# A change to a kernel

A Trainium2 kernel in raw Bass. Each change is traced through the code before it is run; then its result is given, and at the end why.

## The inputs

From the reference program:

~~~python
D_MODEL = 1024
BATCH = 1
SEQ = 256
DEPTH = 2
GRID_W = 64
CTX_LEN = 256
HEAD_DIM = 64
N_BRANCH = 4
BRANCH_W = 256
A_WIDTH = 256
NA_HEADS = 4
NA_WIN_R = 8
NA_WIN_C = 16
GQA_Q_HEADS = 4
GQA_KV_HEADS = 2
GQA_GROUP = GQA_Q_HEADS // GQA_KV_HEADS
Q_BLOCK = 128
ROPE_THETA = 10000.0
RWKV_HEADS = 4
RW = RWKV_HEADS * HEAD_DIM
LORA_W = 64
LORA_A = 64
LORA_G = 128
RW_SHIFT = 3 * RW + LORA_W + LORA_A
D_FF = 2816
NORM_EPS = 1e-6
LN_X_EPS = 64e-5
COLS_A = 3 * A_WIDTH
COLS_NA = 3 * NA_HEADS * HEAD_DIM
COLS_GQA = (GQA_Q_HEADS + 2 * GQA_KV_HEADS) * HEAD_DIM
COLS_RW = RW_SHIFT + LORA_G
D_IN = COLS_A + COLS_NA + COLS_GQA + COLS_RW
kernel_name = 'hybrid_parallel_dit_block'
_drawn_inputs = setup_inputs
def setup_inputs(seed: int = 0) -> dict:
    key = jax.random.key(seed)
    ks = iter(jax.random.split(key, 40))
    L = DEPTH
    D = D_MODEL
    def nrm(shape, scale):
        return jax.random.normal(next(ks), shape, jnp.float32) * scale
    def unif(shape, lo, hi):
        return jax.random.uniform(next(ks), shape, jnp.float32, lo, hi)
    return {
        'x': nrm((BATCH, SEQ, D), 1.0),
        'c': nrm((BATCH, D), 1.0),
        'ctx': nrm((BATCH, CTX_LEN, D), 1.0),
        'c_ctx': nrm((D,), 1.0),
        'ada_w': nrm((L, D, 6 * D), 0.5 * D ** -0.5),
        'ada_b': nrm((L, 6 * D), 0.02),
        'norm_mix_pre': 1.0 + nrm((L, D), 0.02),
        'norm_mix_post': 1.0 + nrm((L, D), 0.02),
        'norm_ffn_pre': 1.0 + nrm((L, D), 0.02),
        'norm_ffn_post': 1.0 + nrm((L, D), 0.02),
        'w_in': nrm((L, D, D_IN), D ** -0.5),
        'conv_a': nrm((L, 3, A_WIDTH), 3 ** -0.5),
        'na_bias': nrm((L, NA_HEADS, 2 * NA_WIN_R - 1, 2 * NA_WIN_C - 1), 0.1),
        'q_norm': 1.0 + nrm((L, HEAD_DIM), 0.02),
        'k_norm': 1.0 + nrm((L, HEAD_DIM), 0.02),
        'rw_mu': unif((L, 2, RW_SHIFT), 0.0, 1.0),
        'rw_w0': unif((L, 2, RW), -6.5, -1.5),
        'rw_w2': nrm((L, 2, LORA_W, RW), 0.1 * LORA_W ** -0.5),
        'rw_a0': nrm((L, 2, RW), 0.1),
        'rw_a2': nrm((L, 2, LORA_A, RW), 0.5 * LORA_A ** -0.5),
        'rw_kk': 0.85 + nrm((L, RW), 0.05),
        'rw_ka': 1.0 + nrm((L, RW), 0.05),
        'rw_rk': nrm((L, RWKV_HEADS, HEAD_DIM), 0.1),
        'rw_g2': nrm((L, LORA_G, RW), LORA_G ** -0.5),
        'rw_ln_w': 1.0 + nrm((L, RW), 0.02),
        'rw_ln_b': nrm((L, RW), 0.02),
        'w_branch': nrm((L, N_BRANCH, BRANCH_W, D), BRANCH_W ** -0.5),
        'w_gate': nrm((L, D, N_BRANCH * D), D ** -0.5),
        'b_gate': nrm((L, N_BRANCH * D), 0.02),
        'w_o': nrm((L, D, D), D ** -0.5),
        'ffn_up': nrm((L, D, 2 * D_FF), D ** -0.5),
        'ffn_conv': nrm((L, 3, 2 * D_FF), 3 ** -0.5),
        'ffn_down': nrm((L, D_FF, D), D_FF ** -0.5),
    }
def setup_inputs(seed=0):
    import zlib
    import numpy as np
    out = dict(_drawn_inputs(seed))
    spreads = {}
    factors = {'norm_mix_pre': 3.723,
     'norm_mix_post': 6.622,
     'norm_ffn_pre': 4.966,
     'norm_ffn_post': 6.781,
     'na_bias': 57.782,
     'q_norm': 33.364,
     'k_norm': 28.719,
     'rw_w2': 57.715,
     'rw_a0': 8.0,
     'rw_kk': 30.665,
     'rw_ka': 4.247,
     'rw_ln_w': 64.0,
     'rw_ln_b': 64.0,
     'b_gate': 8.0}
    for name, (base, spread) in spreads.items():
        noise = np.random.default_rng([zlib.crc32(name.encode()), seed]).standard_normal(out[name].shape)
        drawn = base * np.exp(spread * noise) if base else spread * noise
        out[name] = jnp.asarray(drawn.astype(out[name].dtype))
    for name, factor in factors.items():
        out[name] = (out[name] * factor).astype(out[name].dtype)
    return out
~~~

## The kernel

This version passes the check below. Parts that the changes do not touch are left out, as marked.

~~~python
from contextlib import ExitStack
import numpy as np
import concourse.bass as bass
from concourse import mybir
F32 = mybir.dt.float32
F32R = mybir.dt.float32r
ALU = mybir.AluOpType
ACT = mybir.ActivationFunctionType
AX = mybir.AxisListType.X
P = 128
LAYERS = 2
DM = 1024
KT = DM // P
CTX = 256
LAT = 256
T = CTX + LAT
GRID_W = 64
WIN_R, WIN_C = 8, 16
ZT = 24
DFF = 2816
FT = DFF // P
HD = 64
HEADS = 4
CH = 64
# ... lines 25 to 27 left out
EPS = 1e-6
# ... lines 29 to 37 left out
Z_R, Z_K, Z_V, Z_LORA, Z_G = 16, 18, 20, 22, 23
Z_ORDER = [12, 13, 14, 15] + list(range(12)) + list(range(16, 24))
GATE_EARLY, GATE_ORDER = (0, 1), (2, 0, 1, 3)
# ... lines 41 to 75 left out
RING = 3
SLOT_N = 256
SPLIT = 3
ABREAST = 5
FIRST = 6
FIRST_SLOTS = 4
# ... lines 82 to 87 stand in the diff
    c = np.zeros((P, NCON), np.float32)
    def put(name, a):
        c[:, CON[name]:CON[name] + a.shape[1]] = a
    put("ident", np.eye(P))
    put("ones", np.ones((P, P)))
    put("heads", (p[:, None] // HD == p[None, :] // HD).astype(np.float32))
    sw = np.zeros((P, P))
    ev = np.arange(0, P, 2)
# ... lines 96 to 108 left out
    row, col = (tok // GRID_W).astype(np.float32), (tok % GRID_W).astype(np.float32)
# ... lines 110 to 119 left out
def attention_units(l):
    tiles = range(4) if l == 0 else range(2, 4)
# ... lines 122 to 126 left out
    jobs = []
# ... lines 128 to 146 left out
    before = [("att", 0, i) for i in (4, 10, 16, 22, 28)] + chunks(0) \
        + [("gap", 0, 1)] * 2 + [("gap", 0, 2)] * 2 + [("end", 0, 0)] * 3
    after = [("gap", 1, 0), ("att", 1, 4)] + chunks(1) + [("gap", 1, 1)] * 2 + [("gap", 1, 2)] * 2
    for blocks, points in ((MOD_BEFORE, before), (MOD_AFTER, after)):
        jobs = modulation_jobs(blocks)
# ... lines 152 to 156 left out
FILL = fill_plan()
# ... lines 158 to 171 left out
def job_list():
    jobs = []
    for l in range(LAYERS):
# ... lines 175 to 220 left out
        if l in FUSED:
            jobs += [("sum", l, q) for q in (1, 2, 3, 0)] + FILL.get(("gap", l, 1), []) + FILL.get(("gap", l, 2), [])
        else:
            jobs += [("ss", l, 1)] + FILL.get(("gap", l, 1), [])
# ... lines 225 to 232 stand in the diff
PAIRED = {"LM1", "LM2", "ln", "sx", "sy", "xv", "u0", "ta", "at", "cu", "y1", "y23"}
def bank_plan():
    place, release, needs = {}, {}, {}
# ... lines 236 to 257 left out
def blocks_of(job):
    k, l = job[:2]
    if k == "mod":
        if (l, job[2]) in MOD_FIRST or job[1:] in MOD_GAP:
# ... lines 262 to 266 left out
        return [(("gate", l, job[2] // 2, job[3]), job[2] % 2)]
    if k == "wo":
        return [(("w_o", l, job[2] // 2), job[2] % 2)]
    if k == "up":
# ... lines 271 to 276 stand in the diff
    for job in JOB:
        if job == ("ss", 1, 0):
            for t in Z_ORDER[:SPLIT]:
                slots.setdefault(("w_in", 1, t // 2), len(slots))
        for raw, half in blocks_of(job):
            slots.setdefault(raw, len(slots))
            last_job[raw] = job
            if half is not None:
# ... lines 285 to 287 left out
SLOT, LAST_JOB, HALF, HALF_JOB = streams_of_weights()
HALVES = list(HALF)
def half_plan():
# ... lines 291 to 295 left out
    for m in range(len(HALVES)):
        if m < FIRST:
            k = m
        elif m in extra:
            k = extra[m]
        else:
            k, turn = turn % SPLIT, turn + 1
        slots.append(k)
        olds.append(owner.get(k))
        owner[k] = m
    return slots, olds
# ... lines 307 to 312 stand in the diff
def up_split(l, n):
    u = half_no(("up", l, 0, 0))
# ... lines 315 to 321 stand in the diff
        def sb(name, shape):
            return ctx.enter_context(nc.sbuf_tensor(name, shape, F32))
        def sem(name):
            return ctx.enter_context(nc.semaphore(name))
        con = sb("con", [P, NCON])
        vec = sb("vec", [P, LAYERS * NVEC])
        bm = sb("bm", [P, HEADS, 6, GRID_W])
        ring = sb("ring", [P, RING, KT, SLOT_N])
        cvec = sb("cvec", [P, KT, 2])
        mod = sb("mod", [P, LAYERS, 48, 2])
        amod = sb("amod", [P, 4, 8, 2])
# ... lines 333 to 340 left out
        stat = sb("stat", [P, 3, 4])
        cpad = sb("cpad", [P, KT, STRIP])
        mrow = sb("mrow", [P, 2, SLOT_N])
        ps = ctx.enter_context(nc.psum_tensor("ps", [P, NBANK, 512], F32))
# ... lines 345 to 349 left out
        def at(name, kb, shape, dtype=F32):
            return nc.alloc_sbuf_tensor_at(name, [P] + shape, dtype, offset=base + 1024 * kb)
        X = at("X", 0, [KT, T])
        YB = at("YB", 16, [KT, T])
        Z = at("Z", 32, [ZT, T])
# ... lines 355 to 370 left out
        H2 = at("H2", 100, [2, KT, T], F32R)
        UA = at("UA", 16, [2, 20, T], F32R)
        UB = at("UB", 156, [2, FT - 20, T], F32R)
        CU = at("CU", 96, [2, T])
        F = at("F", 100, [KT, T])
        SQF = at("SQF", 116, [KT, T])
        whi_at = [132, 136, 140, 112, 116, 120, 16, 20, 24]
        wlo_at = [144, 148, 152, 156, 160, 164, 156, 160, 164]
# ... lines 379 to 389 stand in the diff
            o = l * NVEC + VEC[name] + i
            return vec[:, o:o + n]
        Ef = E
        def view(f, o, *dims):
            n = int(np.prod(dims))
# ... lines 395 to 451 left out
        w_used = sem("w_used")
# ... lines 453 to 474 left out
        mm_done = sem("mm_done")
# ... lines 476 to 478 left out
        hi_done = sem("hi_done")
        lo_done = sem("lo_done")
# ... lines 481 to 498 left out
        u_lo = sem("u_lo")
# ... lines 500 to 505 left out
        h_ready = sem("h_ready")
        x_ready = sem("x_ready")
# ... lines 508 to 537 left out
        conv_half = sem("conv_half")
        silu_done = sem("silu_done")
        u_ready = sem("u_ready")
# ... lines 541 to 546 stand in the diff
            return ps[:, k:k + 2, :] if name[0] in PAIRED else ps[:, k, :]
        def even_blocks(v, z):
            if len(v.shape) == 2:
# ... lines 550 to 553 left out
        def filled(eng, name):
            eng.wait_ge(mm_done, done_at(name))
            return bank(name)
        def frees(name):
            return bank_free[RELEASE[name][0]]
        def emptied(eng, name):
            eng.wait_ge(frees(name), RELEASE[name][1])
# ... lines 561 to 584 left out
        def _(sp):
            def ada_first(n):
                o = MOD_FIRST_ORDER.index(n)
                if o >= FIRST_SLOTS:
                    sp.wait_ge(mm_done, done_at(("mod", 0, MOD_FIRST_ORDER[o - FIRST_SLOTS])))
# ... lines 590 to 593 left out
            sp.dma_start(con[:, 0:NCON_EARLY], a["const"][:, 0:NCON_EARLY]).then_inc(const_early, 16)
# ... lines 595 to 607 left out
            for n, name in enumerate(names):
                k, l = name[:2]
                if name == ("up", l, 0, 0):
                    sp.wait_ge(acc_lo, 8 * l + 8)
                    for g in range(4 * l, 4 * l + (4 if l in FUSED else 2)):
                        ada_gap(g)
                if name == ("up", l, 1, 0) and l not in FUSED:
                    for g in (4 * l + 2, 4 * l + 3):
                        sp.wait_ge(mm_done, done_at(("mod",) + MOD_GAP[g - 2]))
# ... lines 617 to 620 left out
                if n == FIRST // 2:
                    sp.dma_start(con[:, NCON_EARLY:NCON], a["const"][:, NCON_EARLY:NCON]).then_inc(const_in, 16)
                if n >= RING:
                    old = names[n - RING]
                    if (old, 0) in HALF:
                        sp.wait_ge(lo_done, max(HALF[(old, x)] for x in range(2) if (old, x) in HALF) + 1)
                    else:
                        sp.wait_ge(mm_done, done_at(LAST_JOB[old]))
                dst = ring[:, n % RING, :, :]
                if k == "ada":
                    src = a["ada_w"][l, :, name[2] * SLOT_N:(name[2] + 1) * SLOT_N]
                elif k == "w_in":
                    src = a["w_in"][l, :, name[2] * SLOT_N:(name[2] + 1) * SLOT_N]
                elif k == "gate":
                    o = name[3] * DM + name[2] * SLOT_N
                    src = a["w_gate"][l, :, o:o + SLOT_N]
                elif k == "w_o":
                    src = a["w_o"][l, :, name[2] * SLOT_N:(name[2] + 1) * SLOT_N]
# ... lines 639 to 649 stand in the diff
            def link(ins):
                links[0] += 1
                ins.then_inc(pool_chain, 1)
                pool.wait_ge(pool_chain, links[0])
            def load_small(l):
                nb = a["na_bias"]
                for h in range(HEADS):
                    for half in range(2):
                        src = bass.AP(nb.tensor,
                                      (l * HEADS + h) * BIAS_N + (5 - half) * BIAS_C + WIN_C - 1 - (GRID_W - 1),
                                      [[1, GRID_W], [BIAS_C, 6], [1, GRID_W]])
                        pool.dma_start(bm[half * HD:(half + 1) * HD, h, :, :], src).then_inc(small_in[l], 16)
            emptied(pool, ("modt", 0, 7))
            load_small(0)
            for l in range(LAYERS):
# ... lines 665 to 669 left out
                pool.wait_ge(h_ready, 16 * l + 8)
# ... lines 671 to 674 left out
                if l:
                    pool.dma_start(xsave[:, :].rearrange("(k p) t -> p k t", p=P), X[:, :, :]).then_inc(x_saved, 16)
# ... lines 677 to 756 left out
                pool.tensor_scalar(siglg[:, c0:c1], siglg[:, c0:c1], 1.0, 0.5, ALU.add, ALU.mult).then_inc(lg_done, 1)
# ... lines 758 to 766 left out
                for n, behind in enumerate(GATE_INPUT_BEHIND):
                    pool.wait_ge(mm_done, done_at((behind[0], l, 1) + behind[1:]))
                    part, k = n // 4, n % 4 * 2
# ... lines 770 to 791 left out
                if l in BRANCH_SPLIT:
                    for i in GATE_ORDER:
                        pool.wait_ge(mm_done, done_at(("br", l, KT - 1, i)))
                        pool.dma_start(X[:, 2 * i:2 * i + 2, c0:c1],
                                       a["xin"][2 * P * i:2 * P * i + 2 * P, c0:c1].rearrange("(k p) t -> p k t", p=P))\
                            .then_inc(x_back[i], 16)
                for j in range(FT):
# ... lines 799 to 808 stand in the diff
            def link(ins):
                links[0] += 1
                ins.then_inc(act_chain, 1)
                act.wait_ge(act_chain, links[0])
            def square(dst, src):
                act.activation(dst, src, ACT.Square).then_inc(sq_ready, 1)
            def norm_root(l, k):
                c0, c1 = cols(l) if k else (0, T)
                s = filled(act, ("ss", l, k))
                act.activation(rt[:, c0:c1], s[:, c0:c1], ACT.Ln, bias=eps[:, 0:1], scale=1.0 / DM)\
                   .then_inc(frees(("ss", l, k)), 1)
                emptied(act, ("ss", l, k))
                act.activation(rs[:, c0:c1], rt[:, c0:c1], ACT.Exp, scale=-0.5).then_inc(root_ready, 1)
            halves = [0]
            def split_until(n):
                while halves[0] < n:
                    m = halves[0]
                    raw, half = HALVES[m]
                    kn = FT % KT if raw[0] == "down" and raw[3] == 2 else KT
                    act.wait_ge(w_in_slot[SLOT[raw] % RING], 16 * (SLOT[raw] // RING + 1))
# ... lines 829 to 841 stand in the diff
                    if job[0] == "mod":
                        s = filled(act, job)
                        n = MOD_NO[job[1:]]
# ... lines 845 to 847 left out
                        act.activation(mrow[:, n % 2, :], s[:, 0:SLOT_N], ACT.Copy).then_inc(frees(job), 1)
            rows = [None, None]
            def norm_finish(l, k, src, dst):
# ... lines 851 to 853 left out
                ss = streams(l) if k else (0, 1)
                c0, c1 = cols(l) if k else (0, T)
                for i in range(KT + 1):
                    if i < KT:
                        act.wait_ge(h_half, 8 * no + i + 1)
                        for s in ss:
                            v = src[:, i, 256 * s:256 * s + 256]
                            ins = act.activation(v, v, ACT.Identity, bias=mod[:, l, shift + i, s:s + 1],
                                                 scale=amod[:, k, i, s:s + 1])
                        ins.then_inc(h_full, 1)
                    if i:
                        act.wait_ge(h_full, 8 * no + i)
                        act.activation(dst[:, 0, i - 1, c0:c1], src[:, i - 1, c0:c1], ACT.Copy).then_inc(h_hi, 1)
# ... lines 867 to 883 left out
            def first_high(i):
                act.wait_ge(h_full, i + 1)
                act.activation(HR[:, 0, i, :], Z[:, i, :], ACT.Copy).then_inc(h_hi, 1)
# ... lines 887 to 895 left out
            for l in range(LAYERS):
# ... lines 897 to 932 left out
                def shift_copy(d, n):
                    i, step = SHIFTS[n], 1 if d == 0 else -1
                    emptied(act, ("z", l, Z_R + i))
                    dst = [zr[d][:, 0, :], zr[d][:, 1, :], zk[d][:, 0, :], zk[d][:, 1, :],
                           vT[d][:, 0, :], vT[d][:, 1, :], lora[d]][i]
                    s0 = c0 // 256 if i < 2 else 0
                    src = Z[:, Z_R + i, :].rearrange("p (s t) -> p s t", s=2)[:, s0:, ::step]
                    act.activation(dst.rearrange("p (s t) -> p s t", s=2)[:, s0:], src, ACT.Copy,
                                   scale=omu[:, 7 * d + i:7 * d + i + 1]).then_inc(shift_half, 1)
# ... lines 942 to 953 left out
                def low_rank(d, p):
# ... lines 955 to 961 left out
                    act.activation(ksc[d][:, p, :], aa[d][:, p, :], ACT.Identity, bias=oka[:, p:p + 1],
                                   scale=hka[:, p:p + 1]).then_inc(kscale_done, 1)
# ... lines 964 to 1193 left out
                if l in FUSED:
# ... lines 1195 to 1197 left out
                    for j in range(KT):
# ... lines 1199 to 1207 left out
                        for x in streams(l):
                            ins = act.activation(OB[:, j, 256 * x:256 * x + 256], s[:, 256 * x:256 * x + 256], ACT.Copy,
                                                 scale=amod[:, 1, j, x:x + 1])
# ... lines 1211 to 1227 left out
                    for i in range(KT):
                        act.wait_ge(h_half, 8 * no + i + 1)
                        for x in streams(l):
                            v = OB[:, i, 256 * x:256 * x + 256]
                            ins = act.activation(v, v, ACT.Identity, bias=mod[:, l, 24 + i, x:x + 1],
                                                 scale=amod[:, 2, i, x:x + 1])
                        ins.then_inc(h_full, 1)
                        act.wait_ge(h_full, 8 * no + i + 1)
                        act.activation(H2[:, 0, i, c0:c1], OB[:, i, c0:c1], ACT.Copy).then_inc(h_hi, 1)
# ... lines 1237 to 1239 left out
                else:
                    act.preload_act_table_set(ROOT_TABLE)
                    for j in range(KT):
# ... lines 1243 to 1246 left out
                        act.activation(OB[:, j, c0:c1], s[:, c0:c1], ACT.Copy).then_inc(frees(("wo", l, j)), 1)
# ... lines 1248 to 1250 left out
                    for i in range(KT):
                        act.wait_ge(x_ready, 16 * l + i + 1)
# ... lines 1253 to 1256 left out
                def product_hi(j):
                    act.wait_ge(u_ready, l * FT + j + 1)
                    act.activation(hidden(0, j)[:, c0:c1], CU[:, j % 2, c0:c1], ACT.Copy).then_inc(u_hi, 1)
                for j in range(FT):
                    for g in range(2):
                        s = filled(act, ("up", l, j, g))
                        split_until(up_split(l, 2 * j + g))
                        if g == 0:
                            if j >= 2:
                                act.wait_ge(u_lo, l * FT + j - 1)
                            dst = CU[:, j % 2, c0:c1]
                        else:
                            dst = (rs, rt)[j % 2][:, c0:c1]
                        act.activation(dst, s[:, c0:c1], ACT.Copy, scale=vc(l, "ffn_conv", 44 + 22 * g + j))\
                           .then_inc(conv_half, 1)
                    if j:
# ... lines 1273 to 1280 stand in the diff
                    if j < KT - 1:
                        split_until(half_no(("down", l, j)) + 6)
                    square(SQF[:, j, c0:c1], s[:, c0:c1])
                    act.activation(F[:, j, c0:c1], s[:, c0:c1], ACT.Copy).then_inc(frees(("down", l, j)), 1)
                norm_root(l, 3)
                fill(("end", l, 0))
        @block.vector
        def _(dve):
# ... lines 1289 to 1294 left out
            def split_until(n):
                while halves[0] < n:
                    m = halves[0]
# ... lines 1298 to 1305 stand in the diff
                for job in FILL.get(point, []):
                    if job[0] == "modt":
                        _, l, n = job
                        s = filled(dve, job)
                        b = vc(l, "ada_b", 2 * n, 2).unsqueeze(2).to_broadcast([P, 2, 2])
                        dve.tensor_tensor(mod[:, l, 2 * n:2 * n + 2, :], s[:, 0:4].rearrange("p (a s) -> p a s", a=2),
                                          b, ALU.add).then_inc(frees(job), 1)
            def gains(l, ks):
# ... lines 1314 to 1316 left out
                for k in ks:
                    m, g = ((8, "mix_pre"), (16, "mix_post"), (32, "ffn_pre"), (40, "ffn_post"))[k]
                    gb = vc(l, g, 0, 8).unsqueeze(2).to_broadcast([P, 8, 2])
                    if k % 2 == 0:
                        ins = dve.scalar_tensor_tensor(amod[:, k, :, :], mod[:, l, m:m + 8, :], 1.0, gb,
                                                       ALU.add, ALU.mult)
                    else:
                        ins = dve.tensor_tensor(amod[:, k, :, :], mod[:, l, m:m + 8, :], gb, ALU.mult)
# ... lines 1325 to 1328 left out
            def norm_apply(l, k, src, tmp, dst):
                c0, c1 = cols(l) if k else (0, T)
                def low(i):
                    dve.wait_ge(h_hi, 8 * (2 * l + k // 2) + i + 1)
                    dve.tensor_tensor(dst[:, 1, i, c0:c1], tmp[:, i, c0:c1], dst[:, 0, i, c0:c1].bitcast(F32),
                                      ALU.subtract).then_inc(h_ready, 1)
# ... lines 1335 to 1340 left out
            def over_rms(l, k, src, tmp, i):
                c0, c1 = cols(l) if k else (0, T)
                dve.wait_ge(root_ready, norm_no(l, k) + 1)
                dve.tensor_tensor(tmp[:, i, c0:c1], src[:, i, c0:c1], rs[:, c0:c1], ALU.mult).then_inc(h_half, 1)
            def residual(l, k, O):
                c0, c1 = cols(l)
                dve.wait_ge(root_ready, norm_no(l, k) + 1)
                for i in range(KT + 1):
                    if i < KT:
                        dve.tensor_tensor(O[:, i, c0:c1], O[:, i, c0:c1], rs[:, c0:c1], ALU.mult).then_inc(scaled, 1)
                    if i:
                        dve.wait_ge(scaled, 8 * (2 * l + k // 2) + i)
                        for s in streams(l):
                            x = X[:, i - 1, 256 * s:256 * s + 256]
                            ins = dve.scalar_tensor_tensor(x, O[:, i - 1, 256 * s:256 * s + 256],
# ... lines 1356 to 1380 left out
            for l in range(LAYERS):
# ... lines 1382 to 1568 left out
                for d in range(2):
# ... lines 1570 to 1668 left out
                    for p in range(2):
                        if d == 1:
                            s = filled(dve, ("y1", l, d, p))
                            emptied(dve, ("y23", l, 0, p))
                            for y in range(2):
                                v = YB[side(y), 6 + p, c0:T].rearrange("p (s t) -> p s t", t=256)
                                ins = dve.tensor_tensor(v, v, out_time(s[side(y), y, c0:T]), ALU.add)
# ... lines 1676 to 1712 left out
                for J in range(4):
                    for i in GATE_ORDER:
                        if (J, i) == MEAN_AT:
                            centred()
                        for j in (2 * J, 2 * J + 1):
# ... lines 1718 to 1726 left out
                            dst = o if i == GATE_ORDER[0] else gt
# ... lines 1728 to 1753 left out
                if l in FUSED:
                    f = FUSED.index(l)
                    gains(l, (1,))
                    for j in range(KT):
# ... lines 1758 to 1769 left out
                        if j:
                            dve.wait_ge(p2_ready, 8 * f + j + 1)
                            ins = dve.tensor_tensor(SQB[:, 6, c0:c1], SQB[:, 6, c0:c1], p2, ALU.add)
# ... lines 1773 to 1781 left out
                    part = lambda q: filled(dve, ("sum", l, q))[:, c0:c1]
# ... lines 1783 to 1822 left out
                else:
# ... lines 1824 to 1833 left out
                    dve.wait_ge(x_ready, 16 * l + 8)
# ... lines 1835 to 1837 left out
                def product_lo(j):
                    dve.wait_ge(u_hi, l * FT + j + 1)
                    dve.tensor_tensor(hidden(1, j)[:, c0:c1], CU[:, j % 2, c0:c1],
                                      hidden(0, j)[:, c0:c1].bitcast(F32), ALU.subtract).then_inc(u_lo, 1)
                for j in range(FT):
                    for g in range(2):
                        split_until(up_split(l, 2 * j + g - 1))
                        dve.wait_ge(conv_half, 2 * (FT * l + j) + g + 1)
# ... lines 1846 to 1848 left out
                        link(dve.scalar_tensor_tensor(o[:, :, 1:256], s[:, :, 0:255], vc(l, "ffn_conv", 22 * g + j),
                                                      o[:, :, 1:256], ALU.mult, ALU.add))
                        dve.scalar_tensor_tensor(o[:, :, 0:255], s[:, :, 1:256], vc(l, "ffn_conv", 88 + 22 * g + j),
# ... lines 1852 to 1858 stand in the diff
                        sum_square(3, SQF, j)
                for j in range(KT):
                    emptied(dve, ("down", l, j))
                residual(l, 3, F)
                fill(("end", l, 0))
                dve.wait_ge(x_ready, 16 * l + 16)
        @block.tensor
        def _(pe):
            def job(name, ahead=0):
                g = JOB[name]
                assert g == count[0] + ahead, (name, g, count[0])
                for k, n in sorted(NEEDS[name]):
                    pe.wait_ge(bank_free[k], n)
                return bank(name)
            count = [0]
            def done(ins):
                count[0] += 1
                ins.then_inc(mm_done, 1)
            def weights(name):
                n = SLOT[name]
                pe.wait_ge(w_in_slot[n % RING], 16 * (n // RING + 1))
# ... lines 1880 to 1889 left out
            def halves(name):
                for raw in blocks_of(name):
                    m = HALF[raw]
                    pe.wait_ge(lo_done, m + 1)
                    yield whi[HALF_SLOT[m]], wlo[HALF_SLOT[m]]
            def project(name, part, c0, c1, kn=KT, made=None):
                o = job(name)
                k = 0
                for hi, lo in halves(name):
                    for i in range(min(KT, kn - k)):
                        if made:
                            pe.wait_ge(made[0], made[1] + k + 1)
                        pe.matmul(o[:, c0:c1], hi[:, i, :], part(0, k), start=(k == 0), stop=False)
                        pe.matmul(o[:, c0:c1], hi[:, i, :], part(1, k), start=False, stop=False)
                        last = pe.matmul(o[:, c0:c1], lo[:, i, :], part(0, k), start=False, stop=(k == kn - 1))
                        k += 1
                    if k < kn:
                        last.then_inc(w_used, 1)
                done(last)
            def project_first(names, part, cs, made, idle):
                outs = [job(name, n) for n, name in enumerate(names)]
                tiles = []
                for name in names:
                    tiles += halves(name)
                for _ in range(idle):
                    pe.matmul(outs[0][:, 0:256], K("ones"), con[:, 0:256], start=True, stop=True)
                order = [(k, n) for k in range(ABREAST) for n in range(len(names))]
                order += [(k, n) for n in range(len(names)) for k in range(ABREAST, KT)]
                for k, n in order:
                    c0, c1 = cs[n]
                    o, (hi, lo) = outs[n][:, c0:c1], tiles[n]
                    if n == 0:
                        pe.wait_ge(made[0], made[1] + k + 1)
                    pe.matmul(o, hi[:, k, :], part(0, k)[:, c0:c1], start=(k == 0), stop=False)
                    pe.matmul(o, hi[:, k, :], part(1, k)[:, c0:c1], start=False, stop=False)
# ... lines 1925 to 1930 stand in the diff
                        continue
                    if name[0] == "mod":
                        if name[1:] in MOD_FIRST:
                            n = MOD_FIRST_ORDER.index(name[2])
                            pe.wait_ge(ada_in[n % FIRST_SLOTS], 16 * (n // FIRST_SLOTS + 1))
                            w = ada[:, n % FIRST_SLOTS, :, :]
                        elif name[1:] in MOD_GAP:
# ... lines 1938 to 1947 left out
                    else:
# ... lines 1949 to 1951 left out
                        row = mrow[:, MOD_NO[name[1:]] % 2, :]
# ... lines 1953 to 1956 left out
            def first_products():
                names = [("z", 0, t) for t in Z_ORDER[:FIRST]]
                sum_squares(0, 0, YB)
                outs = [job(name, JOB[name] - count[0]) for name in names]
                tiles, ready = [], [0]
                def steps(ns, ks):
                    for n in ns:
                        while len(tiles) <= n:
                            tiles.append(next(halves(names[len(tiles)])))
                        hi, lo = tiles[n]
                        o = outs[n]
                        for k in ks:
                            if k >= ready[0]:
                                pe.wait_ge(h_ready, k + 1)
# ... lines 1971 to 1987 left out
            for l in range(LAYERS):
# ... lines 1989 to 2028 left out
                def low_rank(d, p):
# ... lines 2030 to 2032 left out
                    outs = [job((k, l, d, p), n) for n, k in enumerate(("wl", "al"))]
# ... lines 2034 to 2081 left out
                for d in range(2):
# ... lines 2083 to 2235 left out
                    for p in range(2):
                        o = job(("y23", l, d, p))
                        for c in range(NCH // 2 * l, NCH):
                            b, x = c // 2, c % 2
                            at_b = b if d == 0 else 2 * (b // 2) + 1 - b % 2
                            dst = slice(CH * at_b, CH * at_b + CH)
# ... lines 2242 to 2255 left out
                for J in range(4):
                    for i in GATE_ORDER:
# ... lines 2258 to 2269 left out
                        for j in (2 * J, 2 * J + 1) if l in BRANCH_SPLIT else ():
# ... lines 2271 to 2274 left out
                            half = slice(P * (j % 2), P * (j % 2) + P)
# ... lines 2276 to 2301 left out
                if l in FUSED:
# ... lines 2303 to 2315 left out
                    done(pe.matmul(o, K("ones"), XX[:, 0, c0:c1], start=True, stop=True))
                else:
                    sum_squares(l, 1, SQB)
                fill(("gap", l, 1))
                if l not in FUSED:
# ... lines 2321 to 2331 stand in the diff
                sum_squares(l, 3, SQF)
                fill(("end", l, 0))
IN_NAMES = ["const", "vecs", "cs", "xin", "w2a2", "g2", "na_bias", "ada_w", "w_in", "w_branch", "w_gate", "w_o",
            "ffn_up", "ffn_down"]
def kernel(x, c, ctx, c_ctx, ada_w, ada_b, norm_mix_pre, norm_mix_post, norm_ffn_pre, norm_ffn_post,
           w_in, conv_a, na_bias, q_norm, k_norm, rw_mu, rw_w0, rw_w2, rw_a0, rw_a2, rw_kk, rw_ka, rw_rk,
           rw_g2, rw_ln_w, rw_ln_b, w_branch, w_gate, b_gate, w_o, ffn_up, ffn_conv, ffn_down):
# ... lines 2339 to 2350 left out
    order = np.arange(ZT * P)
    q0 = Z_GQ * P
    order[q0:q0 + 256] = q0 + np.concatenate([np.arange(64) + 64 * h for h in (0, 2, 1, 3)])
    arrays = dict(
# ... lines 2355 to 2357 left out
        w2a2=np.concatenate([np.asarray(rw_w2), np.asarray(rw_a2)], axis=2).transpose(0, 2, 1, 3),
        g2=rw_g2, na_bias=na_bias, ada_w=ada_w, w_in=np.asarray(w_in)[:, :, order],
        w_branch=np.asarray(w_branch).reshape(LAYERS, DM, DM), w_gate=w_gate, w_o=w_o, ffn_up=ffn_up,
        ffn_down=ffn_down)
    nc = bacc.Bacc("TRN2", target_bir_lowering=False, num_devices=1, dynamic_dma_scratch_size=2048)
    ins, aps = {}, {}
    for n in IN_NAMES:
# ... lines 2365 to 2371 stand in the diff
~~~

## The check

Each version is built for the chip and then run in the instruction-level simulator with its race detector on. The run must end, and the outputs must be finite and agree with the reference within bounds. A version can fail by a data race, a semaphore race, a deadlock, NaN or inf, wrong values, a read of memory that it has not written, or a refusal by the build. The simulator fills memory that was never written with NaN and refuses most reads of bytes that still belong to an earlier tile.

## Change 1, to the kernel above

~~~diff
--- before.py
+++ after.py
@@ -82,6 +82,10 @@
 FUSED = (0,)
 FUSED_WIDTH = 5
 BRANCH_SPLIT = (0,)
+WIDE = 512
+K_PAIRS = FT // 2
+LAST_PAIRS = 3
+TURN_AT, ROW_AT = (3, 4, 5, 6), (8, 9)
 NBANK = 8
 def constants():
     p = np.arange(P)
@@ -225,8 +229,14 @@
             jobs += [("ss", l, 2)] + FILL.get(("gap", l, 2), [])
         for j in range(FT):
             jobs += [("up", l, j, 0), ("up", l, j, 1)]
-        jobs += [("down", l, j) for j in range(8)]
-        jobs += [("ss", l, 3)] + FILL.get(("end", l, 0), [])
+            if l == LAYERS - 1:
+                jobs += [("xt", n) for n, at in enumerate(TURN_AT) if at == j]
+                jobs += [("row", n) for n, at in enumerate(ROW_AT) if at == j]
+        if l == LAYERS - 1:
+            jobs += [("out", h, b) for h in range(2) for b in range(2)]
+        else:
+            jobs += [("down", l, j) for j in range(8)]
+            jobs += [("ss", l, 3)] + FILL.get(("end", l, 0), [])
     return {name: g for g, name in enumerate(jobs)}
 JOB = job_list()
 MOD_NO = {job[1:]: n for n, job in enumerate(j for j in JOB if j[0] == "mod")}
@@ -271,6 +281,8 @@
         return [(("up", l, job[2] // 2, job[3]), job[2] % 2)]
     if k == "down":
         return [(("down", l, job[2], q), 0) for q in range(3)]
+    if k == "out" and job[2] == 1:
+        return [(("out", job[1], n // 2), n % 2) for n in range(K_PAIRS)]
     return []
 def streams_of_weights():
     slots, last_job, halves, half_job = {}, {}, {}, []
@@ -307,6 +319,8 @@
 HALF_SLOT, HALF_OLD = half_plan()
 def half_no(job):
     return HALF[blocks_of(job)[0]]
+def first_down(l):
+    return half_no(("down", l, 0) if l < LAYERS - 1 else ("out", 0, 1))
 def fused_split(l, j):
     ahead = half_no(("wo", l, j)) + 1 + SPLIT
     return ahead if j < 4 else half_no(("up", l, 0, 0)) + 2 * (j - 4) + 1
@@ -315,7 +329,7 @@
     ahead = u + n + 1 + SPLIT
     if l in FUSED:
         ahead = max(ahead, u + FUSED_WIDTH + 1)
-    return min(ahead, half_no(("down", l, 0)) + SPLIT)
+    return min(ahead, first_down(l) + SPLIT)
 def build(nc, a, out):
     ctx = ExitStack()
     with ctx:
@@ -379,11 +393,23 @@
         whi = [at(f"whi{n}", whi_at[n], [KT, P], F32R) for n in range(FIRST + SPLIT)]
         wlo = [at(f"wlo{n}", wlo_at[n], [KT, P], F32R) for n in range(FIRST + SPLIT)]
         XX = at("XX", 168, [2, T])
+        DIAG = at("DIAG", 164, [KT, P])
+        ROW = at("ROW", 168, [2, WIDE])
+        OM = at("OM", 100, [2, 2, WIDE])
+        OSQ = at("OSQ", 116, [WIDE])
         ada = at("ada", 48, [FIRST_SLOTS, KT, SLOT_N])
         gapbuf = [at(f"gapbuf{n}", (32, 40, 112, 120)[n], [KT, SLOT_N]) for n in range(4)]
         w2a2 = at("w2a2", 126, [2, 256])
         def hidden(part, j):
             return UA[:, part, (j + 6) % 20, :] if j < 20 else UB[:, part, j - 20, :]
+        def ring_half(raw, half, kn=KT):
+            w = ring[:, SLOT[raw] % RING, :, :]
+            if raw[0] == "out":
+                flat = w.rearrange("p k n -> p (k n)")[:, KT * P * half:KT * P * half + KT * P]
+                return flat.rearrange("p (k n) -> p k n", n=P)
+            return w[:, 0:kn, P * half:P * half + P]
+        def wide(w, x):
+            return w[:, 4 * x:4 * x + 4, :].rearrange("p a n -> p (a n)")
         def K(name, n=P):
             return con[:, CON[name]:CON[name] + n]
         def vc(l, name, i=0, n=1):
@@ -541,6 +567,15 @@
         act_chain = sem("act_chain")
         dve_chain = sem("dve_chain")
         pool_chain = sem("pool_chain")
+        turned = sem("turned")
+        diag_made = sem("diag_made")
+        row_made = sem("row_made")
+        out_sq = sem("out_sq")
+        out_log = sem("out_log")
+        out_root = sem("out_root")
+        out_bias = sem("out_bias")
+        out_scaled = sem("out_scaled")
+        out_made = sem("out_made")
         stored = sem("stored")
         def bank(name):
             k = PLACE[name]
@@ -639,11 +674,20 @@
                 elif k == "up":
                     o = name[3] * DFF + name[2] * SLOT_N
                     src = a["ffn_up"][l, :, o:o + SLOT_N]
+                elif k == "out":
+                    k0, k1 = 4 * name[2], min(4 * name[2] + 4, FT)
+                    src = a["ffn_down"][LAYERS - 1, k0 * P:k1 * P, name[1] * WIDE:(name[1] + 1) * WIDE]
+                    dst = dst.rearrange("p k n -> p (k n)")[:, 0:(k1 - k0) * WIDE].rearrange("p (k n) -> p k n", n=WIDE)
                 else:
                     k0, k1 = 8 * name[3], min(8 * name[3] + 8, FT)
                     src = a["ffn_down"][l, k0 * P:k1 * P, name[2] * P:(name[2] + 1) * P]
                     dst = ring[:, n % RING, 0:k1 - k0, 0:P]
                 sp.dma_start(dst, src.rearrange("(k p) n -> p k n", p=P)).then_inc(w_in_slot[n % RING], 16)
+            for b in range(2):
+                for h in range(2):
+                    sp.wait_ge(out_made, 2 * b + h + 1)
+                    sp.dma_start(out[P * b:P * b + P, WIDE * h:WIDE * h + WIDE], OM[:, b, h, :]).then_inc(stored, 16)
+            sp.wait_ge(stored, 16 * 4)
         @block.gpsimd
         def _(pool):
             links = [0]
@@ -799,10 +843,6 @@
                     pool.wait_ge(silu_done, l * FT + j + 1)
                     u = CU[:, j % 2, c0:c1]
                     pool.tensor_tensor(u, u, (rs, rt)[j % 2][:, c0:c1], ALU.mult).then_inc(u_ready, 1)
-            for i in range(KT):
-                pool.wait_ge(x_ready, 24 + i + 1)
-                pool.dma_start(out[i * P:(i + 1) * P, :], X[:, i, CTX:T]).then_inc(stored, 16)
-            pool.wait_ge(stored, 16 * KT)
         @block.scalar
         def _(act):
             links = [0]
@@ -829,13 +869,14 @@
                     if HALF_SLOT[m] >= FIRST:
                         act.wait_ge(mm_done, done_at(("br", raw[1], KT - 1, GATE_ORDER[3])))
                     elif m >= FIRST:
-                        old = HALVES[HALF_OLD[m]][0]
+                        old, was = HALVES[HALF_OLD[m]]
                         if old[0] == "down" and old[3] < 2:
                             act.wait_ge(w_used, 2 * (KT * old[1] + old[2]) + old[3] + 1)
+                        elif old[0] == "out" and 2 * old[2] + was < K_PAIRS - 1:
+                            act.wait_ge(w_used, 2 * KT + (K_PAIRS - 1) * old[1] + 2 * old[2] + was + 1)
                         else:
                             act.wait_ge(mm_done, done_at(HALF_JOB[HALF_OLD[m]]))
-                    act.activation(whi[HALF_SLOT[m]][:, 0:kn, :],
-                                   ring[:, SLOT[raw] % RING, 0:kn, P * half:P * half + P], ACT.Copy).then_inc(hi_done, 1)
+                    act.activation(whi[HALF_SLOT[m]][:, 0:kn, :], ring_half(raw, half, kn), ACT.Copy).then_inc(hi_done, 1)
                     halves[0] += 1
             def fill(point, part=slice(None)):
                 for job in [job for job in FILL.get(point, []) if job[0] == "mod"][part]:
@@ -1273,8 +1314,37 @@
                         product_hi(j - 1)
                     emptied(act, ("up", l, j, 1))
                     act.activation(dst, dst, ACT.Silu).then_inc(silu_done, 1)
+                    if l == LAYERS - 1 and j - 1 in TURN_AT:
+                        n = TURN_AT.index(j - 1)
+                        s = filled(act, ("xt", n)).rearrange("p (i t) -> p i t", i=2)
+                        act.activation(X[:, 2 * n:2 * n + 2, 0:CTX], s, ACT.Copy).then_inc(frees(("xt", n)), 1)
+                    if l == LAYERS - 1 and j - 1 in ROW_AT:
+                        n = ROW_AT.index(j - 1)
+                        s = filled(act, ("row", n))
+                        act.activation(ROW[:, n, :], s, ACT.Copy).then_inc(frees(("row", n)), 1)
                 product_hi(FT - 1)
                 act.preload_act_table_set(ROOT_TABLE)
+                if l == LAYERS - 1:
+                    def out_square(h, b):
+                        s = filled(act, ("out", h, b))
+                        if 2 * h + b:
+                            act.wait_ge(out_sq, 2 * h + b)
+                        act.activation(OSQ[:, :], s, ACT.Square, accum_out=stat[:, 0, 2 * b + h:2 * b + h + 1]).then_inc(out_sq, 1)
+                    first = first_down(l)
+                    split_until(first + K_PAIRS + SPLIT + 1)
+                    out_square(0, 0)
+                    out_square(0, 1)
+                    split_until(first + 2 * K_PAIRS)
+                    for b in range(2):
+                        out_square(1, b)
+                        act.wait_ge(out_bias, b + 1)
+                        act.wait_ge(out_sq, 3 + b)
+                        act.activation(stat[:, 1, 2 + b:3 + b], stat[:, 0, 2 * b + 1:2 * b + 2], ACT.Ln,
+                                       bias=stat[:, 1, b:b + 1], scale=1.0 / DM).then_inc(out_log, 1)
+                        act.wait_ge(out_log, b + 1)
+                        act.activation(stat[:, 2, b:b + 1], stat[:, 1, 2 + b:3 + b], ACT.Exp, scale=-0.5)\
+                           .then_inc(out_root, 1)
+                    continue
                 for j in range(KT):
                     split_until(half_no(("down", l, j)) + (5 if j < KT - 1 else 3))
                     s = filled(act, ("down", l, j))
@@ -1298,8 +1368,7 @@
                     raw, half = HALVES[m]
                     kn = FT % KT if raw[0] == "down" and raw[3] == 2 else KT
                     dve.wait_ge(hi_done, m + 1)
-                    dve.tensor_tensor(wlo[HALF_SLOT[m]][:, 0:kn, :],
-                                      ring[:, SLOT[raw] % RING, 0:kn, P * half:P * half + P],
+                    dve.tensor_tensor(wlo[HALF_SLOT[m]][:, 0:kn, :], ring_half(raw, half, kn),
                                       whi[HALF_SLOT[m]][:, 0:kn, :].bitcast(F32), ALU.subtract).then_inc(lo_done, 1)
                     halves[0] += 1
             def fill(point):
@@ -1852,7 +1921,33 @@
                                                  o[:, :, 0:255], ALU.mult, ALU.add).then_inc(frees(("up", l, j, g)), 1)
                     if j:
                         product_lo(j - 1)
+                    if l == LAYERS - 1 and j < KT:
+                        dve.tensor_scalar(DIAG[:, j, :], K("ident"), amod[:, 3, j, 1:2], None, ALU.mult).then_inc(diag_made, 1)
                 product_lo(FT - 1)
+                if l == LAYERS - 1:
+                    def out_scale(h, b):
+                        s = filled(dve, ("out", h, b))
+                        emptied(dve, ("row", h))
+                        dve.tensor_tensor(OM[:, b, h, :], s, ROW[:, h, :], ALU.mult).then_inc(out_scaled, 1)
+                    first = first_down(l)
+                    split_until(first + K_PAIRS + SPLIT)
+                    for b in range(2):
+                        out_scale(0, b)
+                        dve.wait_ge(out_sq, b + 1)
+                        dve.tensor_scalar(stat[:, 1, b:b + 1], stat[:, 0, 2 * b:2 * b + 1], 1.0 / DM, EPS,
+                                          ALU.mult, ALU.add).then_inc(out_bias, 1)
+                    split_until(first + 2 * K_PAIRS)
+                    for n in range(KT // 2):
+                        emptied(dve, ("xt", n))
+                    for b in range(2):
+                        out_scale(1, b)
+                        dve.wait_ge(out_scaled, 3 + b)
+                        dve.wait_ge(out_root, b + 1)
+                        for h in range(2):
+                            o = OM[:, b, h, :].rearrange("p (i n) -> p i n", n=P)
+                            x = X[:, 4 * h:4 * h + 4, P * b:P * b + P]
+                            dve.scalar_tensor_tensor(o, o, stat[:, 2, b:b + 1], x, ALU.mult, ALU.add).then_inc(out_made, 1)
+                    continue
                 for j in range(KT):
                     split_until(half_no(("down", l, 0)) + min(3 * j + 6, 3 * KT))
                     if 0 < j < KT - 1:
@@ -1925,6 +2020,44 @@
                     last = pe.matmul(o, lo[:, k, :], part(0, k)[:, c0:c1], start=False, stop=(k == KT - 1))
                     if k == KT - 1:
                         done(last)
+            def turn_x(j):
+                for n in [n for n, at in enumerate(TURN_AT) if at == j]:
+                    o = job(("xt", n))
+                    pe.wait_ge(x_ready, 24)
+                    for i in range(2):
+                        for b in range(2):
+                            last = pe.transpose(o[:, CTX * i + P * b:CTX * i + P * b + P],
+                                                X[:, 2 * n + i, CTX + P * b:CTX + P * b + P], K("ident"))
+                    done(last)
+                for n in [n for n, at in enumerate(ROW_AT) if at == j]:
+                    o = job(("row", n))
+                    for i in range(4):
+                        pe.wait_ge(diag_made, 4 * n + i + 1)
+                        last = pe.matmul(o[:, P * i:P * i + P], K("ones"), DIAG[:, 4 * n + i, :], start=True, stop=True)
+                    done(last)
+            def project_tokens(l):
+                for h in range(2):
+                    outs = [job(("out", h, b), b) for b in range(2)]
+                    tiles = []
+                    together = K_PAIRS - LAST_PAIRS * h
+                    order = [(n, x, b) for n in range(together) for x in range(2) for b in range(2)]
+                    order += [(n, x, b) for b in range(2) for n in range(together, K_PAIRS) for x in range(2)]
+                    for n, x, b in order:
+                        if n == len(tiles):
+                            m = half_no(("out", h, 1)) + n
+                            pe.wait_ge(lo_done, m + 1)
+                            tiles.append((whi[HALF_SLOT[m]], wlo[HALF_SLOT[m]]))
+                        k, (hi, lo) = 2 * n + x, tiles[n]
+                        if h == 0 and b == 0:
+                            pe.wait_ge(u_lo, FT * l + k + 1)
+                        u = [hidden(part, k)[:, CTX + P * b:CTX + P * b + P] for part in range(2)]
+                        pe.matmul(outs[b], u[0], wide(hi, x), start=(k == 0), stop=False)
+                        pe.matmul(outs[b], u[0], wide(lo, x), start=False, stop=False)
+                        last = pe.matmul(outs[b], u[1], wide(hi, x), start=False, stop=(k == FT - 1))
+                        if k == FT - 1:
+                            done(last)
+                        elif x and b:
+                            last.then_inc(w_used, 1)
             def fill(point, kind=None):
                 for name in FILL.get(point, []):
                     if kind not in (None, name[0]):
@@ -2321,11 +2454,17 @@
                     sum_squares(l, 2, SQB)
                 fill(("gap", l, 2))
                 ups = [("up", l, j, g) for j in range(FT) for g in range(2)]
-                wide = FUSED_WIDTH if l in FUSED else SPLIT
-                project_first(ups[:wide], lambda x, k: H2[:, x, k, :], [(c0, c1)] * wide, (h_ready, 16 * l + 8),
+                wide_ups = FUSED_WIDTH if l in FUSED else SPLIT
+                project_first(ups[:wide_ups], lambda x, k: H2[:, x, k, :], [(c0, c1)] * wide_ups, (h_ready, 16 * l + 8),
                               IDLE["up"])
-                for name in ups[wide:]:
-                    project(name, lambda x, k: H2[:, x, k, c0:c1], c0, c1)
+                for n, name in enumerate(ups):
+                    if n >= wide_ups:
+                        project(name, lambda x, k: H2[:, x, k, c0:c1], c0, c1)
+                    if l == LAYERS - 1 and name[3] == 1:
+                        turn_x(name[2])
+                if l == LAYERS - 1:
+                    project_tokens(l)
+                    continue
                 for j in range(KT):
                     project(("down", l, j), lambda x, k: hidden(x, k)[:, c0:c1], c0, c1, FT,
                             made=None if j else (u_lo, FT * l))
@@ -2365,7 +2504,7 @@
         v = np.ascontiguousarray(np.asarray(arrays[n]))
         ins["in_" + n] = v
         aps[n] = nc.dram_tensor("in_" + n, v.shape, mybir.dt.from_np(v.dtype), kind="ExternalInput").ap()
-    out = nc.dram_tensor("out", (DM, LAT), F32, kind="ExternalOutput").ap()
+    out = nc.dram_tensor("out", (LAT, DM), F32, kind="ExternalOutput").ap()
     build(nc, aps, out)
     r = run_bass_kernel_spmd(nc, [ins], core_ids=[0])
-    return np.ascontiguousarray(r.results[0]["out"].T)[None]
+    return np.ascontiguousarray(r.results[0]["out"])[None]
~~~

### Trace

1. Hunks in order.
- Constants: `WIDE`, `K_PAIRS`=11, `LAST_PAIRS`=3, `TURN_AT`, `ROW_AT`.
- `job_list`: layer 1 gains four `xt` and two `row` jobs; four `out` jobs replace `down` and `ss 3`.
- `blocks_of`, `first_down`, `up_split`: `out` weight blocks and their half numbers.
- Buffers: `DIAG` at 164 KB, `ROW` at 168, `OM` at 100, `OSQ` at 116; views `ring_half` and `wide`.
- Nine semaphores (`turned` and `row_made` are unused).
- Sync: `out` loads into `ring`, then four stores. Pool: its stores are removed.
- Scalar: slot waits by `w_used`, copies of `xt` and `row`, the norm statistics in `stat`.
- Vector: `DIAG`, scaling, final addition. Tensor: `turn_x`, `project_tokens`.
- Output becomes (LAT, DM), with no host transpose.

2. Do job numbers match PE order? Layer 1 starts with `ups[:3]`, which ends at up(1,0). The loop then projects the rest and calls `turn_x(j)` after each g=1. At j=3 it issues xt 0, at 8 row 0, at 9 row 1, as listed. The out jobs are taken two at a time with `ahead` = 0 and 1, and both finish before the next h. In h=1, out(1,0) reaches k=21 before out(1,1). The assert holds.

3. Weight layout. A ring slot has 8·256 = 2048 elements, which is 4 k-tiles of 512. Block q loads k-tiles 4q to 4q+3; half 0 is elements 0–1023, i.e. k=4q and 4q+1. With n=2q+half, `k = 2 * n + x` agrees. Block 5 loads 1024 elements, and `blocks_of` names only n=10, half 0, so the unloaded upper part is not read. `wide` takes 4·128 = 512 contiguous columns: one moving operand and one 2 KiB bank.

4. Are the slot releases counted correctly? Layer 0 `down` increments `w_used` twice per job (k=8 and 16 of 22), 16 = 2·KT in all. In h=0, n=0..9 increment at x=1, b=1, so 17..26; n=10 goes to `done`. In h=1, n=0..7 give 27..34, and the b=1 tail gives 35 and 36. The wait for old h=0, n=0 is 16+0+0+0+1=17; for h=1, n=7 it is 34. Old n=10 waits for `done_at` of out(0,1), and `HALF_JOB` carries that job. PE matmuls complete in program order, so the b=0 reads are covered.

5. Can the tail stick? b=0 of h=1 needs tiles 8, 9 and 10 together. Three slots rotate, and their old tiles 5, 6, 7 release at 32, 33, 34, before the tail.

The statistics interleave too: ACT splits through first+14 before `out_square(0,0)`. That last half waits for `w_used` 27, i.e. h=1, n=0. PE gets there with low halves up to first+11, while DVE makes halves through first+13 before its first `out_scale`. DVE then waits for `out_sq` 1, which ACT reaches without a DVE low half above first+13. The cycle does not close.

6. Do the ring reloads wait? `(old, 0) in HALF` holds for each out block, and the wait is on `lo_done` of its greatest half. That completion follows both the ACT and DVE reads.

7. Memory overlap. `UB` occupies 156–164 and `DIAG` 164–168. Of the printed buffers, wlo 5 and 8 shared that place; wlo 5 serves the initial tiles and slot 8 is an extra. DVE writes `DIAG` after `conv_half`, which follows `filled` on an up job, so earlier PE reads are complete. `OM` (100–108) and `OSQ` (116–118) lie in `H2`; their writers wait for an out job, later than every up matmul. `ROW` lies on `XX`, whose printed PE read is in layer 0. Other tenants of 164–172 are in left-out lines.

8. Transposed x. `pe.wait_ge(x_ready, 24)` is layer 1's first residual, complete. xt n transposes latent columns of tiles 2n and 2n+1; ACT writes them to columns 0:CTX, disjoint from PE's reads. X then holds token 128b+p, feature 128kk+f at `[p, kk, 128b+f]`, as the final slice `4 * h:4 * h + 4, P * b:P * b + P` wants. DVE waits for all four `xt` releases, which ACT's copies raise.

9. Gain row. `DIAG` j is the identity times `amod[:, 3, j, 1:2]`, the latent stream's gain. Ones times it puts the gain of feature 128j+f in every partition. Row 0 waits for `diag_made` 1..4, row 1 for 5..8, made at DVE j=0..7, before up 8's and 9's products can block them. The four start=True matmuls clear only bits over the bank, and the Trainium skill's PSUM page says data outside the written columns stays. `gains` for k=3 is not printed, but no call stands between the old up loop and the old residual that read it.

10. Norm. `out_sq` order is (0,0),(0,1),(1,0),(1,1). DVE makes ss0/DM+EPS after `out_sq` b+1; ACT's Ln adds ss1/DM after `out_bias` b+1 and `out_sq` 3+b. Exp by -0.5 waits for `out_log`; DVE waits for `out_root`. `stat` cells are distinct, and successive `OSQ` writes are ordered by the `out_sq` wait. The last operation waits for `out_scaled` 3+b, covering both h of token block b. The result is O·gain·root + x, matching the old residual.

11. Nobody releases the out banks. Is one reused? They are the last four jobs, with eight banks in the kernel; no later job needs them. The placement lines are left out.

12. ACT `out_square(h, b)` and DVE `out_scale(h, b)` both read the same out bank, each after `mm_done`. Can these overlap? After `out_sq` 1 both proceed to (0,1), so yes. Both are reads, so bytes and values are unaffected in a memory-ordering sense. The skill's PSUM page counts simultaneous reads by two engines on one bank and quadrant as a collision on silicon, with wrong data. Whether the simulator's detector counts a pair of reads is not shown, so this stays open.

13. Removed waits: Pool's `x_ready` and store waits go with its stores. Sync now waits for `out_made` per store and for `stored` 64 at the end. DVE's last `x_ready` wait has no remaining layer 1 reader.

14. Weighing: counts, layouts, arithmetic and handshakes close. The riskiest new write is `X[:, 2 * n:2 * n + 2, 0:CTX]`, closed by `emptied(dve, ("xt", n))`. The remaining threat is the shared PSUM read of step 12, a bank conflict if reads count. A pass is the likelier forecast, with B the alternative.

Verdict before the run: it passes the check (chance of passing: 72 in 100).

### Result

The version failed with a data race.

~~~text
PsumBankConflict: PSUM bank conflict (core 0): Activation READ(ps) and the earlier DVE READ(ps) both use PSUM bank 5, partitions 0-31, and nothing orders them: the earlier instruction is DVE instruction #1450 and engine Activation is only synchronized with DVE instructions through #1447.
Prior Instruction I-7209 : DVE TensorTensor wait:S[bank_free1]>=79 out=[dt.float32@OM_95_set:[[2048, 128], [1, 512]]] in=[dt.float32@ps_set+2560:[[4096, 128], [1, 512]], dt.float32@ROW_94_set:[[1024, 128], [1, 512]]] op=AluOpType.mult  update:S[out_scaled]++1
Current Instruction I-3960 : ACT Activation wait:S[mm_done]>=886 out=[dt.float32@OSQ_96_set:[[512, 128], [1, 512]], dt.float32@stat_set:[[12, 128], [1, 1]]] in=[dt.float32@ps_set+2560:[[4096, 128], [1, 512]], 0, 1, 0] func=ActivationFunctionType.Square  update:S[out_sq]++1
~~~

## Trying a fix

Step 12 found this fault: the two reads of bank 5 are DVE's `out_scale(0, 0)`, which waits `bank_free1` 79, and Activation's `out_square(0, 0)`, which waits `mm_done` 886. The later pairs have the same slip. Waiting for `out_sq` before every scaling orders all four.

~~~diff
--- before.py
+++ after.py
@@ -1929,4 +1929,5 @@
                         s = filled(dve, ("out", h, b))
                         emptied(dve, ("row", h))
+                        dve.wait_ge(out_sq, 2 * h + b + 1)
                         dve.tensor_tensor(OM[:, b, h, :], s, ROW[:, h, :], ALU.mult).then_inc(out_scaled, 1)
                     first = first_down(l)
~~~

Each square raises `out_sq` in the order (0,0), (0,1), (1,0), (1,1), so 2h+b+1 names the square of the same bank. No square waits for the scaling of its own bank, and `out_bias` 1 and 2 come from the earlier loop. Both low-half batches still precede their scalings, so no cycle is seen. A conflict or race in left-out placements, hidden by the early stop, is the remaining risk. Chance of passing: 85 in 100.

The patched version passed the check.

The run confirms that with the added wait the version passes; the patched version was not run on a chip. The patch cures the fault: each scaling now follows the square of its own bank, and nothing of the change is undone. It gives up the overlap of those two reads. The old `dve.wait_ge(out_sq, b + 1)` in the first loop is now redundant but harmless. No other place in the printed code needs mending.

## Why change 1 failed

The deciding rule is on the Trainium skill's PSUM page and in the message: two engines may not access one bank and quadrant together, reads included. On a chip, overlapping ScalarE and VectorE reads raised `PSUM_COLLISION` on 20 of 20 executes, mostly with wrong data. Before the change ACT alone read each `down` bank, by `square` and the copy to `F`; DVE used the SBUF copy `F` after `emptied(dve, ("down", l, j))`.

The trace in hindsight. Step 12 found the place and then discounted it. It asked whether the two reads overlap, answered "so yes", wrote "Both are reads, so bytes and values are unaffected in a memory-ordering sense", and then cited the PSUM page's rule for simultaneous reads. It left open whether the detector counts reads, although the page includes reads against reads. Step 14 then wrote that the "handshakes close", which they did not for these reads, and called a pass likelier.

The pair in the message is (0,0): DVE's wait on `out_sq` came only after `out_scale(0, b)`, so nothing held that scaling behind its square. The patched version moves the order to where the read is, with a wait inside `out_scale`.

To carry over. When a change lets two engines access one PSUM bank and quadrant, look for a semaphore that orders the two accesses; without one they are a conflict, even if both are reads.
